# A change to a kernel

A Trainium2 kernel in raw Bass for eight cores. Each change is traced through the code before it is run; then its result is given, and at the end why.

## The inputs

From the reference program:

~~~python
D_MODEL = 2048
BATCH = 1
SEQ = 16384
DEPTH = 2
DEC_BATCH = 8
DEC_SEQ = 32
PAST_LEN = 1024
N_MIXERS = 2
N_CONV_LAYERS = (DEPTH + 1) // 2
N_POOL_LAYERS = DEPTH // 2
CONV_WIDTH = 3
CONV_HIST = CONV_WIDTH - 1
POOL_WINDOWS = (2, 4, 8, 16)
POOL_GROUPS = len(POOL_WINDOWS)
POOL_GC = D_MODEL // POOL_GROUPS
POOL_HIST = max(POOL_WINDOWS) - 1
D_FF = 4 * D_MODEL
EPS = 1e-6
def setup_inputs(seed: int = 0) -> dict:
    key = jax.random.key(seed)
    ks = jax.random.split(key, 16)
    f32 = jnp.float32
    D = D_MODEL
    return {
        "x_prompt": jax.random.normal(ks[0], (BATCH, SEQ, D), f32),
        "x_sample": jax.random.normal(ks[1], (DEC_BATCH, DEC_SEQ, D), f32),
        "cache_conv": jax.random.normal(ks[2], (N_CONV_LAYERS, DEC_BATCH, CONV_HIST, D), f32),
        "cache_pool": jax.random.normal(ks[3], (N_POOL_LAYERS, DEC_BATCH, POOL_HIST, D), f32),
        "mix_norm": 1.0 + 0.02 * jax.random.normal(ks[4], (DEPTH, D), f32),
        "ffn_norm": 1.0 + 0.02 * jax.random.normal(ks[5], (DEPTH, D), f32),
        "conv_w_in": jax.random.normal(ks[6], (N_CONV_LAYERS, D, 3 * D), f32) * D ** -0.5,
        "conv_w": jax.random.normal(ks[7], (N_CONV_LAYERS, CONV_WIDTH, D), f32) * CONV_WIDTH ** -0.5,
        "conv_w_out": jax.random.normal(ks[8], (N_CONV_LAYERS, D, D), f32) * D ** -0.5,
        "pool_w": jax.random.normal(ks[9], (N_POOL_LAYERS, POOL_GROUPS, POOL_GC, POOL_GC), f32) * POOL_GC ** -0.5,
        "pool_scale": 1.0 + 0.02 * jax.random.normal(ks[10], (N_POOL_LAYERS, D), f32),
        "ffn_w1": jax.random.normal(ks[11], (DEPTH, D, D_FF), f32) * D ** -0.5,
        "ffn_w2": jax.random.normal(ks[12], (DEPTH, D_FF, D), f32) * D_FF ** -0.5,
        "final_norm": 1.0 + 0.02 * jax.random.normal(ks[13], (D,), f32),
    }
~~~

## The kernel

This version passes the check below.

~~~python
import numpy as np
from contextlib import ExitStack
import concourse.bass as bass
import concourse.mybir as mybir
from concourse.bass_utils import run_bass_kernel_spmd
F32 = mybir.dt.float32
BF16 = mybir.dt.bfloat16
AF = mybir.ActivationFunctionType
ALU = mybir.AluOpType
D, DFF, NPC, NS = 2048, 8192, 2048, 32
NCORES = 8
KC, HG, NG, PGC = D // 128, 8, DFF // 1024, D // 512
CONV_HIST, POOL_HIST = 2, 15
HALO = CONV_HIST + POOL_HIST
EPS = 1e-6
WINDOWS = (2, 4, 8, 16)
P, T, W = 3, 700, 350
NB, NMAIN, NSQ, NRT, NQ, NXS = 8, 6, 8, 3, 3, 6
ZLAG = 3
LATE = 3
NSLAB = 160
G_MIX0, G_MIX1, G_FFN0, G_FFN1, G_FIN, PSCALE, TAP = 0, 1, 2, 3, 4, 5, 6
NVEC = 9
GAIN = (G_MIX0, G_FFN0, G_MIX1, G_FFN1, G_FIN)
LASTP = HALO + NPC - 2 * T
SEGS = [[(0, T)], [(0, T)], [(0, LASTP), (LASTP, T - LASTP)]]
SAMP0 = LASTP
UW = T + 4
QH = 16 + POOL_HIST
QW = 2 * QH + W
SW = QW
NSTATE = 2 * HALO
def pieces(p, s):
    c0, c1 = s * W, (s + 1) * W
    return [(max(c0, a), min(c1, a + n) - max(c0, a), k)
            for k, (a, n) in enumerate(SEGS[p]) if a < c1 and c0 < a + n]
def make_items():
    out, due, late = [], [], []
    count = 0
    def put(item):
        out.append(item)
    def tile(item):
        nonlocal count
        put(item)
        count += 1
        while due and due[0][0] <= count:
            put(due.pop(0)[1])
    def later(lag, *new):
        for item in new:
            due.append((count + lag, item))
        due.sort(key=lambda d: d[0])
    def flush(i, s):
        for d in [d for d in due if d[1][0] in ("ss", "rc") and d[1][2:4] == (i, s)]:
            due.remove(d)
            put(d[1])
    def summed(p, i, s, m, lag):
        later(lag, ("ss", p, i, s, m))
        if m == KC - 1:
            later(lag + 2, ("rc", p, i, s))
    def first_norm(s):
        for m in range(KC):
            put(("z0", 0, m, s))
            put(("ss", 0, 0, s, m))
        put(("rc", 0, 0, s))
    first_norm(0)
    for p in range(P):
        n = 0
        for mp in range(KC // 2):
            for kind in (1, 2, 0):
                for s in range(2):
                    if (p, mp, kind, s) == (0, 0, 1, 1):
                        first_norm(1)
                    for j in range(2):
                        tile(("in", p, mp, kind, s, j))
                        n += 1
                        if p > 0 and n == 4:
                            flush(4, 1)
                        if p > 0 and 4 < n <= 4 + KC:
                            put(("fin", p - 1, n - 5, 1))
        for blk in range(2):
            for s in range(2):
                for m in range(8 * blk, 8 * blk + 8):
                    tile(("wo", p, m, s))
                    summed(p, 1, s, m, 3)
        for l in range(2):
            i = 2 * l + 1
            if l == 0:
                flush(1, 0)
            for n in range(2 * HG):
                tile(("h", p, l, n // HG, n % HG, 0))
                if l == 1 and n < LATE:
                    late.append(("ev",) + (("h", p, l, n // HG, n % HG, 0),))
                    if n == LATE - 1:
                        flush(3, 0)
                        out.extend(late)
                        late.clear()
                if l == 1 and n == LATE:
                    flush(2, 1)
                for k in range(KC):
                    if l == 1 and n == LATE + (14 - LATE) * k // KC:
                        if k == 0:
                            put(("qh", p, 0, 1))
                            put(("qh", p, 1, 1))
                        tile(("pw", p, k, 1))
                        if k + 2 < KC:
                            put(("qh", p, k + 2, 1))
                        if k >= ZLAG:
                            summed(p, 3, 1, k - ZLAG, 5)
                if l == 1 and n == 14:
                    put(("pwend", p, 1))
                    for m in range(KC - ZLAG, KC):
                        summed(p, 3, 1, m, 5)
            if l == 0:
                flush(1, 1)
            for n in range(2 * HG):
                tile(("h", p, l, n // HG, n % HG, 1))
                if l == 1 and n < LATE:
                    late.append(("ev", ("h", p, l, n // HG, n % HG, 1)))
                    if n == LATE - 1:
                        flush(3, 1)
                        out.extend(late)
                        late.clear()
            for g in range(2, NG):
                for m in range(KC):
                    for s in range(2):
                        tile(("f", p, l, g - 2, m, s))
                for q in range(4):
                    for s in range(2):
                        for j in range(2):
                            tile(("h", p, l, g, 2 * q + j, s))
            norm = 2 if l == 0 else 4
            for s in range(2):
                if (l, s) == (1, 0):
                    for n in range(2 * KC):
                        g, m = NG - 2 + n // KC, n % KC
                        tile(("f", p, l, g, m, s))
                        if g == NG - 1:
                            summed(p, 4, s, m, 6)
                        elif p < P - 1:
                            for b in range(2):
                                put(("z0", p + 1, n, b))
                                summed(p + 1, 0, b, n, 3)
                    continue
                for m in range(KC):
                    tile(("ff", p, l, NG - 1, m, s))
                    summed(p, norm, s, m, 4 if (l, s) == (0, 1) else 2)
                    if s == 1 and m == 1 + l:
                        flush(norm, 0)
                    if s == 1 and l == 0:
                        for k in range(KC):
                            if m == 2 + 13 * k // KC:
                                if k == 0:
                                    put(("qh", p, 0, 0))
                                    put(("qh", p, 1, 0))
                                tile(("pw", p, k, 0))
                                if k + 2 < KC:
                                    put(("qh", p, k + 2, 0))
                                if p == P - 1:
                                    tile(("ph", p, k, 0))
                                if k >= ZLAG:
                                    summed(p, 3, 0, k - ZLAG, 5)
                        if m == KC - 1:
                            put(("pwend", p, 0))
                            for k in range(KC - ZLAG, KC):
                                summed(p, 3, 0, k, 5)
                    if s == 1 and l == 1 and m >= 3:
                        for k in range(KC):
                            if m == 3 + 12 * k // KC:
                                put(("fin", p, k, 0))
    flush(4, 1)
    for m in range(KC):
        put(("fin", P - 1, m, 1))
    return out
def slab_of(item):
    k = item[0]
    if k == "in":
        _, p, mp, kind, s, j = item
        return p * NSLAB + 3 * mp + (1, 2, 0).index(kind), j
    if k == "wo":
        _, p, m, s = item
        return p * NSLAB + 24 + m // 2, m % 2
    if k in ("h", "f", "ff"):
        _, p, l, g, a, s = item
        k = k[0]
        at = (8 * g - 4 if g > 1 else 4 * g) if k == "h" else (8 * g + 8 if g < NG - 2 else 4 * g + 32)
        n = p * NSLAB + 32 + 64 * l + at
        return (n + a // 2, a % 2) if k == "h" else (n + a // 4, a % 4)
    return None
def on_pool(item):
    return item[0] == "fin" and item[1] == P - 1 and item[3] == 1 and item[2] % 4 == 3
ITEMS = make_items()
PUT_OFF = {it[1] for it in ITEMS if it[0] == "ev"}
SLAB_LAST = {slab_of(it)[0]: it for it in ITEMS if slab_of(it)}
SLAB_LAST.update({slab_of(it)[0] - 4: it for it in ITEMS if it[0] == "ff"})
class Engine:
    def __init__(self, e):
        self.e, self.seen = e, {}
    def wait_ge(self, sem, value):
        if self.e is not None and self.seen.get(sem.name, 0) < value:
            self.seen[sem.name] = value
            self.e.wait_ge(sem, value)
class Skip:
    def __getattr__(self, name):
        return lambda *a, **k: self
def build_program():
    nc = bass.Bass("TRN2", target_bir_lowering=False)
    def dram(name, shape, kind="ExternalInput"):
        return nc.dram_tensor(name, shape, F32, kind=kind).ap()
    xin = dram("xin", [P, 128, 2, KC, W])
    cvec = dram("cvec", [128, NVEC * KC])
    posv_d = dram("posv", [128, POOL_HIST])
    hist_d = dram("hist", [128, KC * POOL_HIST])
    hist_c = dram("histc", [128, KC * CONV_HIST])
    w_all = dram("w_all", [NSLAB, 128, 4096])
    w_pool = dram("w_pool", [4, 128, 2048])
    y_out = dram("y_out", [P, 128, 2, KC, W], kind="ExternalOutput")
    state_out = dram("state_out", [128, KC, NSTATE], kind="ExternalOutput")
    with ExitStack() as es:
        def sb(name, shape, dt):
            return es.enter_context(nc.sbuf_tensor(name, shape, dt))
        def semaphore(name):
            return es.enter_context(nc.semaphore(name))
        x = sb("x", [128, 2, KC, W], F32)
        z = sb("z", [128, KC, T], BF16)
        scr = sb("scr", [128, 2 * HG, T], BF16)
        slabs = [sb(f"slab{i}", [128, 4096], BF16) for i in range(NB)]
        pslab = [sb(f"pslab{i}", [128, PGC, 512], BF16) for i in range(4)]
        mix = sb("mix", [128, 6 * UW], F32)
        cs, ub, cv = ([mix[:, (2 * a + j) * UW:(2 * a + j + 1) * UW] for j in range(2)] for a in range(3))
        xs = [mix[:, i * UW:i * UW + T] for i in range(NXS)]
        qb = [mix[:, i * QW:(i + 1) * QW] for i in range(NQ)]
        sm = [mix[:, NQ * QW + i * SW:NQ * QW + (i + 1) * SW] for i in range(2)]
        r0, r0sq, r = sb("r0", [128, T], F32), sb("r0sq", [128, T], F32), sb("r", [128, T], F32)
        sq = [sb(f"sq{i}", [128, W], BF16) for i in range(NSQ)]
        rt = [sb(f"rt{i}", [128, W], F32) for i in range(NRT)]
        cvs = sb("cvs", [128, NVEC * KC], F32)
        ones = sb("ones", [128, 128], BF16)
        posv = sb("posv_sb", [128, POOL_HIST], F32)
        tab = sb("tab", [128, 4, POOL_HIST], F32)
        hist = sb("hist_sb", [128, KC, CONV_HIST], F32)
        zhb = sb("zhb", [128, KC, POOL_HIST], BF16)
        ut = sb("ut", [128, KC, CONV_HIST], F32)
        qt = sb("qt", [128, KC, POOL_HIST], F32)
        qh = sb("qh", [128, KC, POOL_HIST], F32)
        st = sb("st", [128, KC, NSTATE], F32)
        ps = es.enter_context(nc.psum_tensor("ps", [128, 8, 512], F32))
        mm_done = semaphore("mm_done")
        act_done = semaphore("act_done")
        dve_done = semaphore("dve_done")
        pool_done = semaphore("pool_done")
        const_in = semaphore("const_in")
        more_in = semaphore("more_in")
        hist_in = semaphore("hist_in")
        slab_full = [semaphore(f"slab_full{i}") for i in range(NB)]
        pslab_full = semaphore("pslab_full")
        x_in = [semaphore(f"x_in{i}") for i in range(8)]
        xs_in = [semaphore(f"xs_in{i}") for i in range(NXS)]
        y_sent = [semaphore(f"y_sent{s}") for s in range(2)]
        state_sent = semaphore("state_sent")
        at = {}
        bank = {}
        slot = {}
        def gv(i, m):
            return cvs[:, i * KC + m:i * KC + m + 1]
        def cols(s):
            return slice(s * W, (s + 1) * W)
        def source(p, m, s):
            return x[:, s, m, :] if p == 0 else xs[m % NXS][:, cols(s)]
        def source_in(p, m, s):
            if p == 0:
                return x_in[4 * s + m // 4], 16
            i = m % NXS
            return xs_in[i], 16 * ((p - 1) * -(-(KC - i) // NXS) + m // NXS + 1)
        def q_before(p, m, s):
            n = s * KC + m - NQ
            return (p, n % KC, n // KC) if n >= 0 else None
        def q_pieces(p, s):
            got, o = [], 0
            for c, n, k in pieces(p, s):
                got.append((c, n, k, o + QH))
                o += QH + n
            return got
        def tensor(eng, e):
            done = n = 0
            users = {}
            def tick(inst, *names):
                nonlocal done
                inst.then_inc(mm_done, 1)
                done += 1
                for name in names:
                    at[name] = (mm_done, done)
            def tile(item):
                nonlocal n
                b = n % NMAIN
                if b in users:
                    eng.wait_ge(*at.get(("out",) + users[b], (dve_done, 0)))
                users[b], bank[item] = item, b
                n += 1
                return b
            def dense(item, view, j, rhs, nk, s):
                b = tile(item)
                for k in range(nk):
                    inst = e.matmul(ps[:, b, :W], view[:, k, j * 128:(j + 1) * 128], rhs[:, k, cols(s)],
                                    start=k == 0, stop=k == nk - 1)
                tick(inst, ("mm",) + item)
            eng.wait_ge(*at.get(("ones",), (dve_done, 0)))
            for it in ITEMS:
                kind, p = it[0], it[1]
                if kind in ("in", "wo", "h", "f", "ff"):
                    sl, j = slab_of(it)
                    s = it[4] if kind == "in" else it[-1]
                    eng.wait_ge(slab_full[sl % NB], 16 * (sl // NB + 1))
                if kind == "in":
                    eng.wait_ge(*at.get(("z0", p, KC - 1, s), (dve_done, 0)))
                    dense(it, slabs[sl % NB][:, :].rearrange("p (k n) -> p k n", k=KC), j, z, KC, s)
                elif kind == "wo":
                    eng.wait_ge(*at.get(("y", p, KC - 1, s), (dve_done, 0)))
                    dense(it, slabs[sl % NB][:, :].rearrange("p (k n) -> p k n", k=KC), j, scr, KC, s)
                elif kind == "h":
                    eng.wait_ge(*at.get(("z", p, 2 * it[2] + 1, KC - 1, s), (act_done, 0)))
                    dense(it, slabs[sl % NB][:, :].rearrange("p (k n) -> p k n", k=KC), j, z, KC, s)
                elif kind == "f":
                    l, g = it[2], it[3]
                    eng.wait_ge(*at.get(("h", p, l, g, HG - 1, s), (act_done, 0)))
                    dense(it, slabs[sl % NB][:, :].rearrange("p (k n) -> p k n", k=HG), j,
                          scr[:, (g % 2) * HG:(g % 2 + 1) * HG, :], HG, s)
                elif kind == "ff":
                    _, p, l, _, m, s = it
                    b = tile(it)
                    for g in (NG - 2, NG - 1):
                        w = sl - 4 * (NG - 1 - g)
                        eng.wait_ge(slab_full[w % NB], 16 * (w // NB + 1))
                        eng.wait_ge(*at.get(("h", p, l, g, HG - 1, s), (act_done, 0)))
                        for k in range(HG):
                            inst = e.matmul(ps[:, b, :W], slabs[w % NB][:, k * 512 + j * 128:k * 512 + (j + 1) * 128],
                                            scr[:, (g % 2) * HG + k, cols(s)],
                                            start=(g, k) == (NG - 2, 0), stop=(g, k) == (NG - 1, HG - 1))
                    tick(inst, ("mm",) + it)
                elif kind == "pw":
                    _, p, m, s = it
                    g = m // PGC
                    eng.wait_ge(pslab_full, 64)
                    eng.wait_ge(*at.get(("z", p, 2, 4 * g + 3, s), (act_done, 0)))
                    dense(it, pslab[g], m % PGC, z[:, g * PGC:(g + 1) * PGC, :], PGC, s)
                elif kind == "ph":
                    _, p, m, s = it
                    g = m // PGC
                    eng.wait_ge(hist_in, 16)
                    b = tile(it)
                    for k in range(PGC):
                        inst = e.matmul(ps[:, b, :POOL_HIST], pslab[g][:, k, (m % PGC) * 128:(m % PGC + 1) * 128],
                                        zhb[:, g * PGC + k, :], start=k == 0, stop=k == PGC - 1)
                    tick(inst, ("mm",) + it)
                elif kind == "ss":
                    _, p, i, s, m = it
                    if m == 0:
                        if ("ss", s) in users:
                            eng.wait_ge(*at.get(("rs",) + users["ss", s], (act_done, 0)))
                        users["ss", s] = (p, i, s)
                    eng.wait_ge(*at.get(("sq", p, i, m, s), (act_done, 0)))
                    tick(e.matmul(ps[:, 6 + s, :W], ones[:, :], sq[slot.get((p, i, m, s), 0)][:, :],
                                  start=m == 0, stop=m == KC - 1), ("ss", p, i, s, m))
        def scalar(eng, e):
            done = nsq = nq = 0
            squared = {}
            held = {}
            def tick(inst, *names):
                nonlocal done
                inst.then_inc(act_done, 1)
                done += 1
                for name in names:
                    at[name] = (act_done, done)
            def square(p, i, m, s, src):
                nonlocal nsq
                b = nsq % NSQ
                if b in squared:
                    eng.wait_ge(*at.get(("ss",) + squared[b], (mm_done, 0)))
                squared[b], slot[p, i, m, s] = (p, i, s, m), b
                nsq += 1
                tick(e.activation(out=sq[b][:, :], in_=src, func=AF.Square), ("sq", p, i, m, s))
            def next_norm(p, i, m, s):
                eng.wait_ge(*at.get(("x", p, i, m, s), (dve_done, 0)))
                if i < 4:
                    read = {1: ("in", p, KC // 2 - 1, 0, s, 1), 2: ("h", p, 0, NG - 1, HG - 1, s),
                            3: ("ph" if p == P - 1 and s == 0 else "pw", p, m // PGC * PGC + 3, s)}[i]
                    eng.wait_ge(*at.get(("mm",) + read, (mm_done, 0)))
                    tick(e.activation(out=z[:, m, cols(s)], in_=x[:, s, m, :], func=AF.Copy, scale=gv(GAIN[i], m)),
                         ("z", p, i, m, s))
                square(p, i, m, s, x[:, s, m, :])
                if on_pool(("fin", p, m, s)) and i == 4:
                    eng.wait_ge(*at.get(("sq", p, i, m, s), (act_done, 0)))
                    tick(e.activation(out=x[:, s, m, :], in_=x[:, s, m, :], func=AF.Copy, scale=gv(G_FIN, m)), ("xg", m))
            eng.wait_ge(const_in, 16)
            for it in ITEMS:
                if it in PUT_OFF:
                    continue
                if it[0] == "ev":
                    it = it[1]
                kind, p = it[0], it[1]
                if kind == "z0":
                    _, p, m, s = it
                    eng.wait_ge(*source_in(p, m, s))
                    square(p, 0, m, s, source(p, m, s))
                elif kind == "in" and it[3] == 2 and it[4] == 1:
                    _, p, mp, _, _, j = it
                    m, u = 2 * mp + j, ub[j]
                    eng.wait_ge(*at.get(("z0", p, KC - 1, 1), (dve_done, 0)))
                    eng.wait_ge(*at.get(("taps", p, mp - 1, j), (dve_done, 0)))
                    eng.wait_ge(*at.get(("consts",), (dve_done, 0)))
                    for k, (a, n) in enumerate(SEGS[p]):
                        tick(e.activation(out=u[:, a + 2 * k:a + 2 * k + 2], func=AF.Copy,
                                          in_=ut[:, m, :] if k == 0 else hist[:, m, :]), ("u hist", p, m))
                    eng.wait_ge(*at.get(("u", p, mp, j, 1), (dve_done, 0)))
                    eng.wait_ge(*at.get(("y", p, m - 2, 1), (dve_done, 0)))
                    for k, (a, n) in enumerate(SEGS[p]):
                        o = a + 2 * (k + 1)
                        tick(e.activation(out=cv[j][:, a:a + n], in_=u[:, o:o + n], func=AF.Copy, scale=gv(TAP + 2, m)),
                             ("tap", p, mp, j))
                    end = SEGS[p][0][1]
                    eng.wait_ge(*at.get(("u hist", p, m), (act_done, 0)))
                    tick(e.activation(out=ut[:, m, :], in_=u[:, end:end + 2], func=AF.Copy), ("u read", p, mp, j))
                    if p == P - 1:
                        e.activation(out=st[:, m, 0:2], in_=u[:, end:end + 2], func=AF.Copy)
                        tick(e.activation(out=st[:, m, 2:4], in_=u[:, SAMP0 + NS + 2:SAMP0 + NS + 4], func=AF.Copy),
                             ("u read", p, mp, j))
                elif kind == "wo":
                    next_norm(p, 1, it[2], it[3])
                elif kind == "h":
                    _, p, l, g, hc, s = it
                    if g >= 2:
                        eng.wait_ge(*at.get(("mm", "f", p, l, g - 2, KC - 1, s), (mm_done, 0)))
                    elif l == 1:
                        eng.wait_ge(*at.get(("mm", "ff", p, 0, NG - 1, KC - 1, s), (mm_done, 0)))
                    else:
                        eng.wait_ge(*at.get(("mm", "wo", p, KC - 1, s), (mm_done, 0)))
                    eng.wait_ge(*at.get(("rt",) + it, (dve_done, 0)))
                    tick(e.activation(out=scr[:, (g % 2) * HG + hc, cols(s)], in_=rt[slot.get(it, 0)][:, :],
                                      func=AF.Square), it)
                elif kind == "ff" or kind == "f" and it[3] == NG - 1:
                    next_norm(p, 2 + 2 * it[2], it[4], it[5])
                elif kind == "pw":
                    _, p, m, s = it
                    eng.wait_ge(*at.get(("q",) + it, (dve_done, 0)))
                    eng.wait_ge(*at.get(("q hist",) + it, (act_done, 0)))
                    q = qb[slot.get(it, 0)]
                    c, n, k, o = q_pieces(p, s)[0]
                    tick(e.activation(out=qt[:, m, :], in_=q[:, o + n - POOL_HIST:o + n], func=AF.Copy),
                         ("q tail",) + it)
                    if m >= ZLAG:
                        next_norm(p, 3, m - ZLAG, s)
                elif kind == "qh":
                    _, p, m, s = it
                    it = ("pw", p, m, s)
                    q = qb[slot.get(it, 0)]
                    eng.wait_ge(*at.get(("y", p, KC - 1, 1), (dve_done, 0)))
                    before = q_before(p, m, s)
                    if before:
                        eng.wait_ge(*at.get(("sums",) + before, (dve_done, 0)))
                        eng.wait_ge(*at.get(("less",) + before, (pool_done, 0)))
                        eng.wait_ge(*at.get(("q tail", "pw") + before, (act_done, 0)))
                    for c, n, k, o in q_pieces(p, s):
                        if k == 1:
                            eng.wait_ge(*at.get(("out", "ph", p, m, 0), (act_done, 0)))
                        if k == 0 and (p, s) > (0, 0):
                            eng.wait_ge(*at.get(("q tail", "pw") + ((p, m, 0) if s else (p - 1, m, 1)), (act_done, 0)))
                        tick(e.activation(out=q[:, o - POOL_HIST:o], in_=qt[:, m, :] if k == 0 else qh[:, m, :],
                                          func=AF.Copy), ("q hist",) + it)
                elif kind == "pwend":
                    for m in range(KC - ZLAG, KC):
                        next_norm(p, 3, m, it[2])
                elif kind == "ph":
                    _, p, m, s = it
                    eng.wait_ge(*at.get(("mm",) + it, (mm_done, 0)))
                    tick(e.activation(out=qh[:, m, :], in_=ps[:, bank[it], :POOL_HIST], func=AF.Copy,
                                      scale=gv(PSCALE, m)), ("out",) + it)
                elif kind == "ss" and it[4] == KC - 1:
                    _, p, i, s, m = it
                    eng.wait_ge(*at.get(it, (mm_done, 0)))
                    if i == 0:
                        eng.wait_ge(*at.get(("cvr", p - 1, KC // 2 - 1, 1), (pool_done, 0)))
                        eng.wait_ge(*at.get(("r", p - 1, 0, s), (dve_done, 0)))
                    else:
                        eng.wait_ge(*at.get(("r", p, i - 1, s) if i > 1 else ("fin", p - 1, KC - 1, s), (dve_done, 0)))
                    to = r0 if i == 0 else r
                    tick(e.activation(out=to[:, cols(s)], in_=ps[:, 6 + s, :W], func=AF.Sqrt, scale=1.0 / D, bias=EPS),
                         ("rs", p, i, s))
        def vector(eng, e):
            done = nrt = nq = 0
            squared, pooled = {}, {}
            def tick(inst, *names):
                nonlocal done
                inst.then_inc(dve_done, 1)
                done += 1
                for name in names:
                    at[name] = (dve_done, done)
            def add_to_x(it, i, m, s):
                eng.wait_ge(*at.get(("mm",) + it, (mm_done, 0)))
                eng.wait_ge(dve_done, summed.get((m, s), 0))
                tick(e.tensor_tensor(out=x[:, s, m, :], in0=ps[:, bank[it], :W], in1=x[:, s, m, :], op=ALU.add),
                     ("x", it[1], i, m, s), ("out",) + it)
                summed[m, s] = done
            def taps(p, mp, j):
                m = 2 * mp + j
                eng.wait_ge(*at.get(("tap", p, mp, j), (act_done, 0)))
                for t in (1, 0):
                    for k, (a, n) in enumerate(SEGS[p]):
                        o = a + 2 * k + t
                        tick(e.scalar_tensor_tensor(out=cv[j][:, a:a + n], in0=ub[j][:, o:o + n], scalar=gv(TAP + t, m),
                                                    in1=cv[j][:, a:a + n], op0=ALU.mult, op1=ALU.add),
                             ("taps", p, mp, j))
                    eng.wait_ge(dve_done, done)
            def pool_end(p, m, s):
                b = pooled[m]
                eng.wait_ge(*at.get(("less", p, m, s), (pool_done, 0)))
                eng.wait_ge(dve_done, sums_done[m])
                for c, n, k, o in q_pieces(p, s):
                    tick(e.scalar_tensor_tensor(out=x[:, s, m, c - s * W:c - s * W + n], in0=sm[b][:, o:o + n], scalar=1.0 / WINDOWS[m // PGC],
                                                in1=x[:, s, m, c - s * W:c - s * W + n], op0=ALU.mult, op1=ALU.add), ("x", p, 3, m, s))
                summed[m, s] = done
            summed, sums_done = {}, {}
            tick(e.memset(ones[:, :], 1.0), ("ones",))
            tick(e.memset(ut[:, :, :], 0.0))
            tick(e.memset(qt[:, :, :], 0.0))
            eng.wait_ge(const_in, 16)
            for it in ITEMS:
                if it in PUT_OFF:
                    continue
                if it[0] == "ev":
                    it = it[1]
                kind, p = it[0], it[1]
                if kind == "z0":
                    _, p, m, s = it
                    eng.wait_ge(*source_in(p, m, s))
                    eng.wait_ge(*at.get(("mm", "h", p - 1, 1, NG - 1, HG - 1, s), (mm_done, 0)))
                    tick(e.tensor_scalar(out=z[:, m, cols(s)], in0=source(p, m, s), scalar1=gv(G_MIX0, m),
                                         scalar2=None, op0=ALU.mult), it)
                elif kind == "rc":
                    _, p, i, s = it
                    to = r0 if i == 0 else r
                    eng.wait_ge(*at.get(("rs", p, i, s), (act_done, 0)))
                    if i == 0:
                        eng.wait_ge(*at.get(("cvr", p - 1, KC // 2 - 1, 1), (pool_done, 0)))
                    tick(e.reciprocal(out=to[:, cols(s)], in_=to[:, cols(s)]), ("r", p, i, s))
                    eng.wait_ge(dve_done, done)
                    if i == 0:
                        tick(e.tensor_tensor(out=r0sq[:, cols(s)], in0=r0[:, cols(s)], in1=r0[:, cols(s)], op=ALU.mult))
                        eng.wait_ge(dve_done, done)
                elif kind == "in":
                    _, p, mp, kd, s, j = it
                    b, m = bank.get(it, 0), 2 * mp + j
                    if it == ("in", 0, 0, 2, 0, 0):
                        eng.wait_ge(more_in, 32)
                        for g, w in enumerate(WINDOWS):
                            tick(e.tensor_scalar(out=tab[:, g, :], in0=posv[:, :], scalar1=float(w), scalar2=1.0 / w,
                                                 op0=ALU.min, op1=ALU.mult))
                        eng.wait_ge(dve_done, done)
                        tick(e.reciprocal(out=tab[:, :, :], in_=tab[:, :, :]), ("consts",))
                    if kd == 0 and s == 0 and j == 0:
                        taps(p, mp, 1)
                    eng.wait_ge(*at.get(("mm",) + it, (mm_done, 0)))
                    if kd == 1:
                        if p > 0:
                            eng.wait_ge(*at.get(("sq", p, 0, KC - 1, 1), (act_done, 0)))
                        tick(e.tensor_tensor(out=cs[j][:, cols(s)], in0=ps[:, b, :W], in1=r0sq[:, cols(s)], op=ALU.mult),
                             ("out",) + it, ("c", p, mp, s, j))
                    elif kd == 2:
                        eng.wait_ge(*at.get(("c", p, mp, s, j), (dve_done, 0)))
                        eng.wait_ge(*at.get(("u read", p, mp - 1, j), (act_done, 0)))
                        for c, n, k in pieces(p, s):
                            o = c + 2 * (k + 1)
                            tick(e.tensor_tensor(out=ub[j][:, o:o + n], in0=cs[j][:, c:c + n],
                                                 in1=ps[:, b, c - s * W:c - s * W + n], op=ALU.mult),
                                 ("out",) + it, ("u", p, mp, j, s))
                        if s == 1 and j == 1:
                            taps(p, mp, 0)
                    else:
                        eng.wait_ge(*at.get(("cvr", p, mp, j), (pool_done, 0)))
                        eng.wait_ge(*at.get(("mm", "ff", p - 1, 1, NG - 1, KC - 1, 1), (mm_done, 0)))
                        tick(e.tensor_tensor(out=scr[:, m, cols(s)], in0=ps[:, b, :W], in1=cv[j][:, cols(s)], op=ALU.mult),
                             ("out",) + it, ("y", p, m, s))
                elif kind == "wo":
                    _, p, m, s = it
                    eng.wait_ge(x_in[4 * s + m // 4], 16 * (p + 1))
                    add_to_x(it, 1, m, s)
                elif kind == "h":
                    _, p, l, g, hc, s = it
                    b = nrt % NRT
                    eng.wait_ge(*at.get(("mm",) + it, (mm_done, 0)))
                    if b in squared:
                        eng.wait_ge(*at.get(squared[b], (act_done, 0)))
                    squared[b], slot[it] = it, b
                    nrt += 1
                    eng.wait_ge(*at.get(("r", p, 2 * l + 1, s), (dve_done, 0)))
                    tick(e.scalar_tensor_tensor(out=rt[b][:, :], in0=ps[:, bank.get(it, 0), :W], scalar=0.0, in1=r[:, cols(s)],
                                                op0=ALU.max, op1=ALU.mult), ("rt",) + it, ("out",) + it)
                elif kind in ("f", "ff"):
                    _, p, l, g, m, s = it
                    add_to_x(it, (2 + 2 * l) if g == NG - 1 else ("part", l, g), m, s)
                elif kind == "pw":
                    _, p, m, s = it
                    b, g = nq % NQ, m // PGC
                    w, q, sums = WINDOWS[g], qb[b], sm[nq % 2]
                    slot[it], pooled[m] = b, nq % 2
                    parts = q_pieces(p, s)
                    before = q_before(p, m, s)
                    if before:
                        eng.wait_ge(*at.get(("less",) + before, (pool_done, 0)))
                        eng.wait_ge(*at.get(("q tail", "pw") + before, (act_done, 0)))
                    nq += 1
                    if m < NQ:
                        eng.wait_ge(*at.get(("y", p, KC - 1, 1), (dve_done, 0)))
                        for c, n, k, o in parts:
                            tick(e.memset(q[:, o - QH:o - POOL_HIST], 0.0))
                    eng.wait_ge(*at.get(("r", p, 2, s), (dve_done, 0)))
                    if p == P - 1 and s == 1:
                        for to, c in ((2 * CONV_HIST, SAMP0), (2 * CONV_HIST + POOL_HIST, SAMP0 + NS)):
                            tick(e.scalar_tensor_tensor(out=st[:, m, to:to + POOL_HIST], in0=x[:, s, m, c - s * W - POOL_HIST:c - s * W],
                                                        scalar=gv(G_MIX1, m), in1=r[:, c - POOL_HIST:c],
                                                        op0=ALU.mult, op1=ALU.mult), ("pool state", m))
                    eng.wait_ge(*at.get(("mm",) + it, (mm_done, 0)))
                    for c, n, k, o in parts:
                        tick(e.scalar_tensor_tensor(out=q[:, o:o + n], in0=ps[:, bank.get(it, 0), c - s * W:c - s * W + n],
                                                    scalar=gv(PSCALE, m), in1=r[:, c:c + n], op0=ALU.mult, op1=ALU.mult),
                             ("out",) + it, ("q",) + it)
                    eng.wait_ge(*at.get(("q hist",) + it, (act_done, 0)))
                    eng.wait_ge(dve_done, done)
                    end = parts[-1][3] + parts[-1][1]
                    if g == 0:
                        tick(e.tensor_tensor(out=sums[:, QH:end], in0=q[:, QH:end], in1=q[:, QH - 1:end - 1], op=ALU.add))
                    else:
                        for c, n, k, o in parts:
                            a = o - POOL_HIST
                            tick(e.tensor_tensor_scan(out=sums[:, a:o + n], data0=q[:, a:o + n], data1=q[:, a - w:o + n - w],
                                                      initial=0.0, op0=ALU.add, op1=ALU.subtract))
                    if p == 0 and s == 0:
                        a = QH + HALO
                        eng.wait_ge(dve_done, done)
                        tick(e.tensor_tensor(out=sums[:, a:a + POOL_HIST], in0=sums[:, a:a + POOL_HIST], in1=tab[:, g, :],
                                             op=ALU.mult))
                    sums_done[m] = done
                    at["sums", p, m, s] = dve_done, done
                    if m > 0:
                        pool_end(p, m - 1, s)
                elif kind == "pwend":
                    pool_end(p, KC - 1, it[2])
                elif kind == "fin" and not on_pool(it):
                    _, p, m, s = it
                    eng.wait_ge(*at.get(("r", p, 4, s), (dve_done, 0)))
                    tick(e.scalar_tensor_tensor(out=x[:, s, m, :], in0=x[:, s, m, :], scalar=gv(G_FIN, m),
                                                in1=r[:, cols(s)], op0=ALU.mult, op1=ALU.mult), it)
        def gpsimd(eng, e):
            done = 0
            def tick(inst, *names):
                nonlocal done
                inst.then_inc(pool_done, 1)
                done += 1
                for name in names:
                    at[name] = (pool_done, done)
            def load(n):
                e.dma_start(out=slabs[n % NB][:, :], in_=w_all[n % NSLAB]).then_inc(slab_full[n % NB], 16)
            def load_pool():
                for g in range(4):
                    e.dma_start(out=pslab[g][:, :, :], in_=w_pool[g].rearrange("p (k n) -> p k n", k=PGC)).then_inc(
                        pslab_full, 16)
                e.dma_start(out=zhb[:, :, :], in_=hist_d.rearrange("p (k n) -> p k n", k=KC)).then_inc(hist_in, 16)
            def scale(p, mp, j):
                eng.wait_ge(*at.get(("taps", p, mp, j), (dve_done, 0)))
                eng.wait_ge(*at.get(("r", p, 0, 1), (dve_done, 0)))
                tick(e.tensor_tensor(out=cv[j][:, 0:T], in0=cv[j][:, 0:T], in1=r0[:, :], op=ALU.mult), ("cvr", p, mp, j))
            for n in range(NB):
                if n == 1 or n == 2:
                    for q in range(4):
                        eng.wait_ge(x_in[4 * (n - 1) + q], 16)
                load(n)
            for it in ITEMS:
                kind, p = it[0], it[1]
                if kind in ("in", "wo", "h", "f", "ff"):
                    for n in (slab_of(it)[0] - 4, slab_of(it)[0]):
                        if it == SLAB_LAST.get(n) and n + NB < P * NSLAB:
                            eng.wait_ge(*at.get(("mm",) + it, (mm_done, 0)))
                            load(n + NB)
                if kind == "in" and it[3:] == (2, 1, 1):
                    scale(p, it[2], 0)
                elif kind == "in" and it[3:] == (0, 0, 0):
                    scale(p, it[2], 1)
                elif it == ("h", 0, 0, 2, 0, 0):
                    load_pool()
                elif kind == "pw":
                    _, p, m, s = it
                    eng.wait_ge(*at.get(("q",) + it, (dve_done, 0)))
                    for c, n, k, o in q_pieces(p, s):
                        tick(e.tensor_tensor(out=x[:, s, m, c - s * W:c - s * W + n], in0=x[:, s, m, c - s * W:c - s * W + n], in1=qb[slot.get(it, 0)][:, o:o + n],
                                             op=ALU.subtract), ("less", p, m, s))
                elif kind == "fin" and on_pool(it):
                    _, p, m, s = it
                    eng.wait_ge(*at.get(("r", p, 4, s), (dve_done, 0)))
                    eng.wait_ge(*at.get(("xg", m), (act_done, 0)))
                    tick(e.tensor_tensor(out=x[:, s, m, :], in0=x[:, s, m, :], in1=r[:, cols(s)], op=ALU.mult), it)
        def sync(eng, e):
            e.dma_start(out=cvs[:, :], in_=cvec).then_inc(const_in, 16)
            def load_x(p, s):
                for q in range(4):
                    e.dma_start(out=x[:, s, 4 * q:4 * q + 4, :], in_=xin[p][:, s, 4 * q:4 * q + 4, :]).then_inc(
                        x_in[4 * s + q], 16)
            for s in range(2):
                load_x(0, s)
            e.dma_start(out=posv[:, :], in_=posv_d).then_inc(more_in, 16)
            e.dma_start(out=hist[:, :, :], in_=hist_c.rearrange("p (k n) -> p k n", k=KC)).then_inc(more_in, 16)
            for p in range(P):
                if p < P - 1:
                    eng.wait_ge(*at.get(("x", p, 3, KC - 1, 1), (dve_done, 0)))
                    eng.wait_ge(*at.get(("q tail", "pw", p, KC - 1, 1), (act_done, 0)))
                    for m in range(KC):
                        if m >= NXS:
                            eng.wait_ge(*at.get(("z0", p + 1, m - NXS, 1), (dve_done, 0)))
                            eng.wait_ge(*at.get(("sq", p + 1, 0, m - NXS, 1), (act_done, 0)))
                        e.dma_start(out=xs[m % NXS].rearrange("p (s w) -> p s w", s=2), in_=xin[p + 1][:, :, m, :]).then_inc(xs_in[m % NXS], 16)
                for s in range(2):
                    for q in range(4):
                        eng.wait_ge(*at.get(("fin", p, 4 * q + 2, s), (dve_done, 0)))
                        eng.wait_ge(*at.get(("fin", p, 4 * q + 3, s), (dve_done, 0)))
                        e.dma_start(out=y_out[p][:, s, 4 * q:4 * q + 4, :], in_=x[:, s, 4 * q:4 * q + 4, :]).then_inc(
                            y_sent[s], 16)
                if p < P - 1:
                    for s in range(2):
                        eng.wait_ge(y_sent[s], 64 * (p + 1))
                        load_x(p + 1, s)
            eng.wait_ge(*at.get(("u read", P - 1, KC // 2 - 1, 1), (act_done, 0)))
            eng.wait_ge(*at.get(("pool state", KC - 1), (dve_done, 0)))
            e.dma_start(out=state_out, in_=st[:, :, :]).then_inc(state_sent, 16)
            eng.wait_ge(state_sent, 16)
            for s in range(2):
                eng.wait_ge(y_sent[s], 64 * P)
        for _ in range(2):
            for program in (tensor, scalar, vector, gpsimd, sync):
                program(Engine(None), Skip())
        with nc.Block() as block:
            @block.tensor
            def _(e):
                tensor(Engine(e), e)
            @block.scalar
            def _(e):
                scalar(Engine(e), e)
            @block.vector
            def _(e):
                vector(Engine(e), e)
            @block.gpsimd
            def _(e):
                gpsimd(Engine(e), e)
            @block.sync
            def _(e):
                sync(Engine(e), e)
    return nc
def slab_weights(w_in, w_out, w1, w2):
    got = np.empty((NSLAB, 128, 4096), np.float32)
    def put(n, w):
        k = w.shape[0] // 128
        got[n] = w.reshape(k, 128, w.shape[1]).transpose(1, 0, 2).reshape(128, 4096)
    for it in ITEMS:
        if it[0] == "ev" or it[1] > 0 or slab_of(it) is None:
            continue
        n, j = slab_of(it)
        if j > 0 or it[-1 if it[0] != "in" else 4] > 0:
            continue
        if it[0] == "in":
            c = it[3] * D + it[2] * 256
            put(n, w_in[:, c:c + 256])
        elif it[0] == "wo":
            put(n, w_out[:, it[2] * 128:it[2] * 128 + 256])
        elif it[0] == "h":
            c = it[3] * 1024 + it[4] * 128
            put(n, w1[it[2]][:, c:c + 256])
        else:
            for g in (NG - 2, NG - 1) if it[0] == "ff" else (it[3],):
                put(n - 4 * (it[3] - g), w2[it[2]][g * 1024:(g + 1) * 1024, it[4] * 128:it[4] * 128 + 512])
    return got
def host_inputs(core, x_prompt, x_sample, cache_conv, cache_pool, mix_norm, ffn_norm, conv_w,
                pool_scale, final_norm, w_all, w_pool):
    s0 = core * NPC
    frames = np.zeros((P * T, D), np.float32)
    lo = max(s0 - HALO, 0)
    frames[lo - (s0 - HALO):HALO + NPC] = x_prompt[0][lo:s0 + NPC]
    frames[HALO + NPC:HALO + NPC + NS] = x_sample[core]
    xin = frames.reshape(P, 2, W, KC, 128).transpose(0, 4, 1, 3, 2)
    vecs = [mix_norm[0], mix_norm[1], ffn_norm[0], ffn_norm[1], final_norm, pool_scale[0],
            conv_w[0, 0], conv_w[0, 1], conv_w[0, 2]]
    cvec = np.concatenate([v.reshape(KC, 128).T for v in vecs], axis=1)
    posv = np.broadcast_to((s0 + 1 + np.arange(POOL_HIST)).astype(np.float32)[None, :], (128, POOL_HIST))
    hist, histc = (c[0, core].reshape(-1, KC, 128).transpose(2, 1, 0).reshape(128, -1) for c in (cache_pool, cache_conv))
    return {
        "xin": np.ascontiguousarray(xin),
        "cvec": np.ascontiguousarray(cvec, dtype=np.float32),
        "posv": np.ascontiguousarray(posv),
        "hist": np.ascontiguousarray(hist),
        "histc": np.ascontiguousarray(histc),
        "w_all": w_all,
        "w_pool": w_pool,
    }
_NC_CACHE = {}
def kernel(x_prompt, x_sample, cache_conv, cache_pool, mix_norm, ffn_norm, conv_w_in, conv_w, conv_w_out,
           pool_w, pool_scale, ffn_w1, ffn_w2, final_norm):
    if "nc" not in _NC_CACHE:
        _NC_CACHE["nc"] = build_program()
    def f32(a):
        return np.asarray(a, dtype=np.float32)
    w_all = slab_weights(f32(conv_w_in)[0], f32(conv_w_out)[0], f32(ffn_w1), f32(ffn_w2))
    w_pool = np.ascontiguousarray(f32(pool_w)[0].reshape(4, PGC, 128, 512).transpose(0, 2, 1, 3).reshape(4, 128, 2048))
    in_maps = [host_inputs(core, f32(x_prompt), f32(x_sample), f32(cache_conv), f32(cache_pool), f32(mix_norm),
                           f32(ffn_norm), f32(conv_w), f32(pool_scale), f32(final_norm), w_all, w_pool)
               for core in range(NCORES)]
    res = run_bass_kernel_spmd(_NC_CACHE["nc"], in_maps, core_ids=list(range(NCORES)))
    ys = [o["y_out"].transpose(0, 2, 4, 3, 1).reshape(P * T, D) for o in res.results]
    states = [o["state_out"].transpose(2, 1, 0).reshape(NSTATE, D) for o in res.results]
    y_prompt = np.concatenate([y[HALO:HALO + NPC] for y in ys], axis=0)[None]
    y_sample = np.stack([y[HALO + NPC:HALO + NPC + NS] for y in ys], axis=0)
    conv_p = states[-1][0:2][None, None]
    conv_s = np.stack([a[2:4] for a in states], axis=0)[None]
    pool_p = states[-1][4:19][None, None]
    pool_s = np.stack([a[19:34] for a in states], axis=0)[None]
    return tuple(np.ascontiguousarray(a) for a in (y_prompt, y_sample, conv_p, pool_p, conv_s, pool_s))
~~~

## The check

Each version is built for the chip and then run in the instruction-level simulator with its race detector on. The run must end, and the outputs must be finite and agree with the reference within bounds. A version can fail by a data race, a semaphore race, a deadlock, NaN or inf, wrong values, a read of memory that it has not written, or a refusal by the build. The simulator fills memory that was never written with NaN and refuses most reads of bytes that still belong to an earlier tile.

## Change 1, to the kernel above

~~~diff
--- before.py
+++ after.py
@@ -455,8 +455,7 @@
                     eng.wait_ge(*at.get(("y", p, KC - 1, 1), (dve_done, 0)))
                     before = q_before(p, m, s)
                     if before:
-                        eng.wait_ge(*at.get(("sums",) + before, (dve_done, 0)))
-                        eng.wait_ge(*at.get(("less",) + before, (pool_done, 0)))
+                        eng.wait_ge(*at.get(("diff",) + before, (dve_done, 0)))
                         eng.wait_ge(*at.get(("q tail", "pw") + before, (act_done, 0)))
                     for c, n, k, o in q_pieces(p, s):
                         if k == 1:
@@ -486,7 +485,7 @@
                          ("rs", p, i, s))
         def vector(eng, e):
             done = nrt = nq = 0
-            squared, pooled = {}, {}
+            squared, sums_of = {}, {0: None, 1: None}
             def tick(inst, *names):
                 nonlocal done
                 inst.then_inc(dve_done, 1)
@@ -495,10 +494,11 @@
                     at[name] = (dve_done, done)
             def add_to_x(it, i, m, s):
                 eng.wait_ge(*at.get(("mm",) + it, (mm_done, 0)))
-                eng.wait_ge(dve_done, summed.get((m, s), 0))
+                if (m, s) in summed:
+                    eng.wait_ge(*summed[m, s])
                 tick(e.tensor_tensor(out=x[:, s, m, :], in0=ps[:, bank[it], :W], in1=x[:, s, m, :], op=ALU.add),
                      ("x", it[1], i, m, s), ("out",) + it)
-                summed[m, s] = done
+                summed[m, s] = dve_done, done
             def taps(p, mp, j):
                 m = 2 * mp + j
                 eng.wait_ge(*at.get(("tap", p, mp, j), (act_done, 0)))
@@ -509,15 +509,7 @@
                                                     in1=cv[j][:, a:a + n], op0=ALU.mult, op1=ALU.add),
                              ("taps", p, mp, j))
                     eng.wait_ge(dve_done, done)
-            def pool_end(p, m, s):
-                b = pooled[m]
-                eng.wait_ge(*at.get(("less", p, m, s), (pool_done, 0)))
-                eng.wait_ge(dve_done, sums_done[m])
-                for c, n, k, o in q_pieces(p, s):
-                    tick(e.scalar_tensor_tensor(out=x[:, s, m, c - s * W:c - s * W + n], in0=sm[b][:, o:o + n], scalar=1.0 / WINDOWS[m // PGC],
-                                                in1=x[:, s, m, c - s * W:c - s * W + n], op0=ALU.mult, op1=ALU.add), ("x", p, 3, m, s))
-                summed[m, s] = done
-            summed, sums_done = {}, {}
+            summed = {}
             tick(e.memset(ones[:, :], 1.0), ("ones",))
             tick(e.memset(ut[:, :, :], 0.0))
             tick(e.memset(qt[:, :, :], 0.0))
@@ -599,12 +591,12 @@
                 elif kind == "pw":
                     _, p, m, s = it
                     b, g = nq % NQ, m // PGC
-                    w, q, sums = WINDOWS[g], qb[b], sm[nq % 2]
-                    slot[it], pooled[m] = b, nq % 2
+                    w, q, sums = WINDOWS[g], qb[b], sm[(nq + 1) % 2]
+                    slot[it], slot["sums", it] = b, (nq + 1) % 2
                     parts = q_pieces(p, s)
                     before = q_before(p, m, s)
                     if before:
-                        eng.wait_ge(*at.get(("less",) + before, (pool_done, 0)))
+                        eng.wait_ge(*at.get(("diff",) + before, (dve_done, 0)))
                         eng.wait_ge(*at.get(("q tail", "pw") + before, (act_done, 0)))
                     nq += 1
                     if m < NQ:
@@ -624,6 +616,9 @@
                              ("out",) + it, ("q",) + it)
                     eng.wait_ge(*at.get(("q hist",) + it, (act_done, 0)))
                     eng.wait_ge(dve_done, done)
+                    if sums_of[nq % 2]:
+                        eng.wait_ge(*at.get(("x", p, 3) + sums_of[nq % 2], (pool_done, 0)))
+                    sums_of[nq % 2] = (m, s)
                     end = parts[-1][3] + parts[-1][1]
                     if g == 0:
                         tick(e.tensor_tensor(out=sums[:, QH:end], in0=q[:, QH:end], in1=q[:, QH - 1:end - 1], op=ALU.add))
@@ -637,12 +632,11 @@
                         eng.wait_ge(dve_done, done)
                         tick(e.tensor_tensor(out=sums[:, a:a + POOL_HIST], in0=sums[:, a:a + POOL_HIST], in1=tab[:, g, :],
                                              op=ALU.mult))
-                    sums_done[m] = done
-                    at["sums", p, m, s] = dve_done, done
-                    if m > 0:
-                        pool_end(p, m - 1, s)
-                elif kind == "pwend":
-                    pool_end(p, KC - 1, it[2])
+                    eng.wait_ge(dve_done, done)
+                    for c, n, k, o in parts:
+                        tick(e.scalar_tensor_tensor(out=sums[:, o:o + n], in0=sums[:, o:o + n], scalar=1.0 / w, in1=q[:, o:o + n],
+                                                    op0=ALU.mult, op1=ALU.subtract), ("diff", p, m, s))
+                    summed[m, s] = at.get(("x", p, 3, m, s), (pool_done, 0))
                 elif kind == "fin" and not on_pool(it):
                     _, p, m, s = it
                     eng.wait_ge(*at.get(("r", p, 4, s), (dve_done, 0)))
@@ -687,10 +681,11 @@
                     load_pool()
                 elif kind == "pw":
                     _, p, m, s = it
-                    eng.wait_ge(*at.get(("q",) + it, (dve_done, 0)))
+                    eng.wait_ge(*at.get(("diff", p, m, s), (dve_done, 0)))
                     for c, n, k, o in q_pieces(p, s):
-                        tick(e.tensor_tensor(out=x[:, s, m, c - s * W:c - s * W + n], in0=x[:, s, m, c - s * W:c - s * W + n], in1=qb[slot.get(it, 0)][:, o:o + n],
-                                             op=ALU.subtract), ("less", p, m, s))
+                        xp = x[:, s, m, c - s * W:c - s * W + n]
+                        tick(e.tensor_tensor(out=xp, in0=xp, in1=sm[slot.get(("sums", it), 0)][:, o:o + n], op=ALU.add),
+                             ("x", p, 3, m, s))
                 elif kind == "fin" and on_pool(it):
                     _, p, m, s = it
                     eng.wait_ge(*at.get(("r", p, 4, s), (dve_done, 0)))
~~~

### Trace

1. The diff, in order.
 - ScalarE `qh`: the waits on `("sums",)+before` (DVE) and `("less",)+before` (Pool) become one on `("diff",)+before` (DVE).
 - `vector`: `pooled` is dropped and `sums_of = {0: None, 1: None}` is added.
 - `add_to_x`: `summed[m, s]` now holds a (semaphore, value) pair.
 - `pool_end` and `sums_done` are removed.
 - `pw` on DVE: `sums` is `sm[(nq + 1) % 2]`, its index is recorded as `slot["sums", it]`, and the wait before the q buffer is reused is on `diff`.
 - Before the sums are written there is a new wait on `("x", p, 3) + sums_of[nq % 2]`, a Pool event.
 - After the sums, an in-place `sums * 1/w - q` is written under the name `diff`, and `pwend` on DVE is gone.
 - Pool `pw`: it waits on `diff`, adds `sm[...]` into `x`, and publishes `("x", p, 3, m, s)`.

2. Indices. With nq = 0 before the increment, `sums` is `sm[1]` and the slot value is 1. After `nq += 1`, nq % 2 = 1, so `sums_of[1]` describes `sm[1]`. For nq = 1 both give 0. The buffer and its record agree on every trip, and Pool reads `sm[slot.get(("sums", it), 0)]`, the same index, which the dry runs have filled.

3. q buffer reuse. Does removing the `less` wait expose q? Pool no longer reads `qb`. The remaining readers are the DVE sums, the DVE `diff` and the ScalarE tail copy. `diff` is issued behind `eng.wait_ge(dve_done, done)` after the sums, so its count covers both DVE reads. The tail has its own wait, `("q tail", "pw") + before`. That reuse is covered.

4. Arithmetic. The old result was x - q + sums/w. The new one is x + (sums/w - q). For p = 0, s = 0 the `tab` correction multiplies 15 columns before the new instruction, which sits behind `eng.wait_ge(dve_done, done)`. The in-place `scalar_tensor_tensor` has one output and two SBUF inputs with equal ranges, all starting at partition 0. The values agree up to rounding.

5. x accesses. Pool writes x[:, s, m] after `diff`. Have the ScalarE readers of norm 2 finished? `q` needs `("r", p, 2, s)`, which follows the `rs` of all 16 `ss` matmuls, each of which waited for its square. The z copies are waited for by the `pw` matmuls of that group. The `pool state` reads on DVE precede `diff` in the same semaphore count. Later `add_to_x` waits on `summed[m, s]`, now the Pool pair. `next_norm(p, 3, ...)` uses `at.get(("x", p, 3, m, s), ...)`, which yields the Pool pair since only Pool publishes that name. The same holds for sync's wait before the `xs` loads, and Pool's last addition also covers its last read of `sm`. GpSimd operands are SBUF fp32, so PSUM is not involved.

6. The new wait, first trips, p = 0. `sums_of` starts with None twice. For (m, s) = (0, 0), nq = 1: `sums_of[1]` is None, no wait, then it becomes (0, 0). For (1, 0), nq = 2: `sums_of[0]` is None, then (1, 0). For (2, 0), nq = 3: the wait is on `("x", 0, 3, 0, 0)`, which Pool produces after `diff` of (0, 0, 0), already issued. Middle trip, (0, 1), nq = 17: `sums_of[1]` is (14, 0), so the wait is on `("x", 0, 3, 14, 0)`, also in the past. Last trip, (15, 1), nq = 32: `sums_of[0]` is (13, 1), fine. At the end of the pass `sums_of[1]` = (14, 1) and `sums_of[0]` = (15, 1).

7. The pass boundary. Is the record cleared, or does it carry p? It is created once at the head of `vector`, outside `for it in ITEMS`, and only `(m, s)` is stored. At p = 1, (m, s) = (0, 0), nq = 33, 33 % 2 = 1, and `sums_of[1]` is (14, 1). The line `eng.wait_ge(*at.get(("x", p, 3) + sums_of[nq % 2], (pool_done, 0)))` therefore asks for `("x", 1, 3, 14, 1)`, with the current p. The real previous user was `("x", 0, 3, 14, 1)`.

8. Might that name be missing, so that the default 0 applies and nothing waits? The two dry runs, `for _ in range(2): for program in (...)`, run every engine before the block is built, and `at` is shared and never cleared. Pool's tick in the dry run has stored `("x", 1, 3, 14, 1)` with its full count. The real build thus emits a wait for that value. Could `seen` suppress it? On DVE the largest `pool_done` value seen so far belongs to pass 0 or to `cvr` of pass 1, both earlier on Pool's list than the pass-1 half-1 additions. The wait is emitted.

9. Who can raise `pool_done` so far? `make_items` puts `("pw", p, k, 0)` inside the l = 0 `ff` loop and `("pw", p, k, 1)` inside the later l = 1 `h` loop. Pool walks ITEMS in order and meets `("pw", 1, 0, 0)` first, where it waits on `("diff", 1, 0, 0)`. DVE produces that only after the wait of step 7. DVE needs Pool's (1, 14, 1), and Pool needs DVE's (1, 0, 0). The Trainium skill states that VectorE's queue is strict FIFO, so no later DVE instruction can pass the blocked one. The cycle does not depend on timing.

10. Other waits cannot release it: no other engine increments `pool_done`. ScalarE and TensorE also stop, since they need the pass-1 q values, `x` and `r`.

11. Weighing. Pass 0 traces clean for q, `sm` and x, with values equal to the old ones up to rounding. At the first pooled column block of pass 1, DVE waits for a Pool event of the same pass's second half, while Pool waits for DVE's current block. This is certain on every schedule and comes before any output of pass 1 is finished. The forecast is a deadlock.

Verdict before the run: it deadlocks (chance of passing: 3 in 100).

### Result

The version deadlocked.

~~~text
DeadlockException: Deadlock detected!
simulate(): machine quiescent with 5 timeline(s) still parked — deadlock:
  Core 0: DVE waits for PL, PL waits for DVE.
  Core 0: DVE is stuck at I-43574 (EventSemaphore, just before kernel.py:624): pool_done (Sem103) is 64 and must be >= 95. PL I-48449 (TensorTensor, kernel.py:687) would add 1, but comes 1 instruction after I-48448, where PL is stuck; 99 more instructions would add to it.
  Core 0: PL is stuck at I-48448 (EventSemaphore, just before kernel.py:687): dve_done (Sem102) is 1622 and must be >= 1624. DVE I-43575 (TensorTensor, kernel.py:624) would add 1, but comes 1 instruction after I-43574, where DVE is stuck; 1698 more instructions would add to it.
  Core 0: PE is stuck at I-18525 (EventSemaphore, just before kernel.py:361): act_done (Sem101) is 953 and must be >= 957. ACT I-37237 (Activation, kernel.py:447) would add 1, but comes 2 instructions after I-37235, where ACT is stuck; 1032 more instructions would add to it.
  Core 0: ACT is stuck at I-37235 (EventSemaphore, just before kernel.py:447): dve_done (Sem102) is 1622 and must be >= 1626. DVE I-43575 (TensorTensor, kernel.py:624) would add 1, but comes 1 instruction after I-43574, where DVE is stuck; 1698 more instructions would add to it.
  Core 0: SP is stuck at I-49154 (EventSemaphore, just before kernel.py:712): pool_done (Sem103) is 64 and must be >= 96. PL I-48449 (TensorTensor, kernel.py:687) would add 1, but comes 1 instruction after I-48448, where PL is stuck; 99 more instructions would add to it.
~~~

## Trying a fix

Step 7 found it. DVE, before kernel.py:624, wants `pool_done` 95, the pass-1 addition (14, 1): 64 + 16 + 15. PL, before 687, wants `dve_done` 1624, the `diff` behind that wait. `sums_of` must keep the pass of the buffer's previous user.

~~~diff
--- before.py
+++ after.py
@@ -618,6 +618,6 @@
                     eng.wait_ge(dve_done, done)
                     if sums_of[nq % 2]:
-                        eng.wait_ge(*at.get(("x", p, 3) + sums_of[nq % 2], (pool_done, 0)))
-                    sums_of[nq % 2] = (m, s)
+                        eng.wait_ge(*at.get(("x",) + sums_of[nq % 2], (pool_done, 0)))
+                    sums_of[nq % 2] = (p, 3, m, s)
                     end = parts[-1][3] + parts[-1][1]
                     if g == 0:
~~~

At pass 1 the first wait becomes `("x", 0, 3, 14, 1)`, whose count is at most 48, and `pool_done` already stands at 64. Within a pass the name is unchanged, two trips back, so Pool's reads of `sm` stay covered. The patch adds no buffer. Passes 1 and 2 have not run yet, so a hidden race on `mix` or `x` is the remaining risk; sync's wait on Pool's last addition guards the `xs` loads. Chance of passing: 93 in 100.

The patched version passed the check.

The run confirms that all three passes finish without a deadlock or a reported race, with outputs in bounds; the patched version was not run on a chip. The patch cures the fault, gives up nothing of the change, and the code shows no other place to mend. "Passes 1 and 2 have not run yet" is false of pass 1: `pool_done` at 64 already includes its 16 `cvr` ticks.

## Why change 1 failed

The rule comes from the code and the message: a wait must not need an increment that depends on what follows it. The cycle is in the emitted waits, and the Trainium skill's PSUM page makes the VectorE and GpSimdE queues strict FIFO, so a chip would hang too (not run). Before the change only DVE wrote and read `sm`, so its reuse needed no Pool count, and `q_before` keeps the pass in its key.

The trace in hindsight. The forecast was right. Steps 7 to 9 decided it, and they hold. The message settles step 8's question whether the wait is emitted: DVE is parked on it. Step 6's pass-0 trips agree, since the simulator got through them, and the patched version leaves their waits as they were.

To carry over. When a change adds a table remembering a buffer's last user across passes, check that the wait names that user in its own pass, by a key that carries the pass or by a stored count. Where dry runs prefill the event names, a key rebuilt with the current pass can name a future event instead of falling back to 0.
